# Two-layer transformer: mLSTM mixer, sliding-window attention, gated convolutional feed-forward, per-layer embedding

A Trainium2 kernel in raw Bass, and a series of changes to it. Each change is traced through the code, then its result is given.

Each engine runs its own program, and the programs meet only through counted semaphores. Weights arrive in chunks over two `raw` slots; the scalar engine makes the high part `wH`, the vector engine makes the remainder `wL`, and the tensor engine multiplies both into two alternating PSUM tiles, ordered by `s_raw`, `s_high`, `s_low`, `s_mm` and `s_read`. The stages run through a mixer, an `up`/`down` feed-forward with a three-tap convolution and SiLU gate, and a `ple` embedding stage, for two layers; the second layer's mixer is sliding-window attention over 16 groups. Sums of squares for the norms go through `sq`, or `cv` for `qkv`, and either `sums` on the tensor engine or `acc` on the vector engine. The Pool engine issues loads and stores that wait on the counters of the work that they depend on.

## The inputs

The reference program's inputs, by name, type and shape:

~~~text
x_prompt: float32 [1, 512, 1024]
x_sample: float32 [8, 1, 1024]
p_prompt: float32 [2, 1, 512, 256]
p_sample: float32 [2, 8, 1, 256]
state_mlstm_C: float32 [1, 8, 4, 128, 256]
state_mlstm_n: float32 [1, 8, 4, 128]
state_mlstm_m: float32 [1, 8, 4]
cache_swa_k: float32 [1, 8, 128, 4, 64]
cache_swa_v: float32 [1, 8, 128, 4, 64]
state_conv: float32 [2, 8, 2, 5632]
g_pre_mix: float32 [2, 1024]
g_post_mix: float32 [2, 1024]
g_pre_ffn: float32 [2, 1024]
g_post_ffn: float32 [2, 1024]
g_ple: float32 [2, 1024]
ml_w_in: float32 [1, 1024, 3080]
ml_b_gate: float32 [1, 8]
ml_w_out: float32 [1, 1024, 1024]
sw_w_in: float32 [1, 1024, 1536]
sw_sinks: float32 [1, 16]
sw_w_out: float32 [1, 1024, 1024]
ffn_w_up: float32 [2, 1024, 5632]
ffn_conv_w: float32 [2, 3, 5632]
ffn_conv_b: float32 [2, 5632]
ffn_w_down: float32 [2, 2816, 1024]
ple_w_proj: float32 [2, 256, 1024]
ple_w_gate: float32 [2, 1024, 1024]
~~~

## The kernel

This version passes the check below. Parts that the changes do not touch are left out, as marked.

~~~python
from contextlib import ExitStack
import concourse.bass as bass
from concourse import mybir
F32 = mybir.dt.float32
F32R = mybir.dt.float32r
ALU = mybir.AluOpType
ACT = mybir.ActivationFunctionType
AXX = mybir.AxisListType.X
P = 128
D = 1024
KT = D // P
SEQ, DEC = 512, 8
T = SEQ + DEC
HT = T // 2
NL = 2
EPS = 1e-6
NH, DV = 4, 256
DK_SCALE = float(P) ** -0.5
NB = SEQ // P
HD = 64
NKV, NG = 4, 4
NQ = NKV * NG
QK_SCALE = float(HD) ** -0.5
PAST, WINDOW, THETA = 2048, 128, 10000.0
FT = 22
UP = 2 * FT
DKH = FT // 2
EKT = 2
KMAX = DKH
CW = 3
NEG = -1.0e30
GATE2 = 32
STAGES = [("kv", 13, KT), ("qo", 12, KT), ("mout", KT, KT),
# ... lines 34 to 36 left out
ORDER = [name for name, _, _ in STAGES]
COUNT = {name: n for name, n, _ in STAGES}
DEPTHK = {name: k for name, _, k in STAGES}
# ... lines 40 to 44 left out
XSET = {s: KT * i for i, s in enumerate(["kv", "mout", "up0", "ple0", "qkv", "sout", "up1", "ple1"])}
NORM = {s: i for i, s in enumerate(["kv", "mout", "up0", "down0", "ple0", "qkv",
                                    "sout", "up1", "down1", "ple1"])}
ON_PE = {s: KT * i for i, s in enumerate(["kv", "up0", "ple0", "up1", "ple1"])}
ON_DVE = {s: (KT + 1) * i for i, s in enumerate(["mout", "down0", "qkv", "sout", "down1"])}
COPIED = {s: KT * i for i, s in enumerate(["mout", "down0", "sout", "down1"])}
G_PRE_MIX, G_POST_MIX, G_PRE_FFN, G_POST_FFN, G_PLE = range(5)
C_IDENT, C_ONES, C_CAUSAL, C_PERM, C_BAND = 0, P, 2 * P, 3 * P, 4 * P
C_SEL, C_HOT = 6 * P, 6 * P + NH * P
C_ALL = C_HOT + NH * NH
class Step:
    def __init__(self, i, k, by=2):
        self.i, self.k, self.by = i, k, by
    def __add__(self, n):
        return Step(self.i, self.k + n, self.by)
    def at(self, add=0):
        return self.by * self.i + (self.k + add)
    def pair(self, add=0):
        return self.by // 2 * self.i + (self.k // 2 + add)
class Chain:
    def __init__(self, eng, sem):
        self.eng, self.sem, self.n = eng, sem, 0
    def did(self, ins):
        ins.then_inc(self.sem, 1)
        self.n += 1
    def link(self, ins):
        self.did(ins)
        self.eng.wait_ge(self.sem, self.n)
def static(st):
    return isinstance(st.i, int)
def unroll(stage):
    return 4 if stage[:4] == "down" else 2
# ... lines 77 to 87 left out
def build(nc, g):
    with ExitStack() as ctx:
        def at(name, shape, offset, dt=F32):
            return nc.alloc_sbuf_tensor_at(name, shape, dt, offset=offset)
        def size(shape):
            n = 4
            for s in shape[1:]:
                n *= s
            return (n + 31) // 32 * 32
        class Region:
            def __init__(self, start):
                self.top = start
            def __call__(self, name, shape, dt=F32):
                t = at(name, shape, self.top, dt)
                self.top += size(shape)
                assert self.top <= nc.sbuf_usable_end, (name, self.top - nc.sbuf_usable_end)
                return t
        def sem(name):
            return ctx.enter_context(nc.semaphore(name))
        def psum(name, shape):
            return ctx.enter_context(nc.psum_tensor(name, shape, F32))
# ... lines 109 to 117 left out
        cg = sb("cg", [P, T])
        cv = sb("cv", [P, T])
        sq = sb("sq", [P, 2, T])
        acc = sb("acc", [P, T])
        rstd = sb("rstd", [P, T])
        convw = sb("convw", [P, UP, 4])
        prev = sb("prev", [P, UP, CW - 1, DEC])
        newrows = sb("newrows", [P, UP, 2 + DEC])
        gains = sb("gains", [P, NL, 5, KT])
        const = sb("const", [P, C_ALL])
        eps = sb("eps", [P, 1])
        touch = sb("touch", [P, 1])
        ident = const[:, C_IDENT:C_IDENT + P]
        ones = const[:, C_ONES:C_ONES + P]
        causal = const[:, C_CAUSAL:C_CAUSAL + P]
        perm = const[:, C_PERM:C_PERM + P]
        band = const[:, C_BAND:C_BAND + 2 * P]
        sel = const[0:NH, C_SEL:C_SEL + NH * P].rearrange("k (h m) -> k h m", h=NH)
        hot = const[:, C_HOT:C_HOT + NH * NH].rearrange("p (h m) -> p h m", h=NH)
        arena = sb.top
        y_down = at("y_down", [P, KT, T], xL_at)
        ff = Region(arena)
        hidH = ff("hidH", [P, FT, T], F32R)
        hidL = ff("hidL", [P, FT, T], F32R)
        em = Region(arena)
        pxH = em("pxH", [P, KT, T], F32R)
# ... lines 144 to 201 left out
        s_raw = [sem(f"weights_in{k}") for k in range(2)]
        s_high, s_low = sem("weights_high"), sem("weights_low")
        s_mm, s_read = sem("chunk_done"), sem("tile_read")
        s_eps, s_h = sem("eps_set"), sem("h_ready")
        s_xh, s_xr, s_sq, s_squ = sem("x_high"), sem("x_ready"), sem("squared"), sem("squares_summed")
        s_acc, s_ss, s_root, s_rstd = sem("acc_done"), sem("sum_ready"), sem("root_ready"), sem("rstd_ready")
        s_yc, s_dve, s_act = sem("y_copied"), sem("dve_step"), sem("act_step")
        s_cw, s_pv0, s_ca, s_cc = sem("conv_in"), sem("conv_past"), sem("conv_first"), sem("conv_done")
        s_silu, s_gated, s_hh, s_hid = sem("silu_done"), sem("gated"), sem("hid_high"), sem("hid_ready")
        s_pad, s_p, s_ph, s_pr = sem("pad_zero"), sem("p_in"), sem("p_high"), sem("p_ready")
        s_sig, s_side = sem("sigmoid_done"), sem("side_read")
        s_pleh, s_psq = sem("ple_h"), sem("ple_square")
        s_out = sem("stored")
        s_st, s_nabs, s_ln, s_rows, s_rexp = (sem("state_in"), sem("gate_abs"), sem("gate_ln"),
                                              sem("rows_ready"), sem("rows_exp"))
        s_cols, s_dml, s_wcol, s_bcr = sem("cols_ready"), sem("col_shift"), sem("wcol_ready"), sem("cols_read")
        s_turn, s_trd, s_tra, s_tsr = sem("turned"), sem("turn_read_dve"), sem("turn_read_act"), sem("turn_samples")
        s_mb, s_diag, s_expd, s_score, s_prob = (sem("m_spread"), sem("diag_ready"), sem("decay_ready"),
                                                 sem("scores_ready"), sem("prob_ready"))
# ... lines 221 to 238 left out
        def slot(stage, k):
            return (CHUNK0[stage] + k) % 2
        def pslot(stage, k):
            return (TILE0[stage] + k) % 2
        def halves(ap):
            return ap.rearrange("p (q t) -> p q t", q=2)
        def following(stage):
            i = ORDER.index(stage) + 1
            return ORDER[i] if i < len(ORDER) else None
# ... lines 248 to 269 left out
        def _(pool):
            nc.gpsimd.memset(eps[:], EPS).then_inc(s_eps, 1)
            pool.dma_start(gbias[0:GATE2 + NH, :], g.gate_bias).then_inc(s_gb, 16)
            pool.dma_start(minit[:], g.m_in).then_inc(s_st, 16)
# ... lines 274 to 293 left out
            for b in range(2):
                pool.wait_ge(s_cst[b], 16 * DEC // 2)
            pool.wait_ge(s_out, 16 * stored)
            for layer in range(NL):
                up, down, ple = f"up{layer}", f"down{layer}", f"ple{layer}"
                if layer:
                    pool.wait_ge(s_hid, FT)
                    pool.wait_ge(s_out, 16 * stored)
                pool.dma_start(convw[:], g.convw[layer]).then_inc(s_cw, 16)
                pool.dma_start(prev[:], g.conv_prev[layer]).then_inc(s_cw, 16)
                pool.wait_ge(s_afin if layer == 0 else s_rope, NH + 1 if layer == 0 else 2 + KT)
                nc.gpsimd.memset(u[:, :, 0:2], 0.0).then_inc(s_pad, 1)
                pool.wait_ge(s_hid, FT * (layer + 1))
                pool.dma_start(g.newrows[layer], newrows[:]).then_inc(s_out, 16)
                stored += 1
                pool.wait_ge(s_mm, CHUNK0[ple])
                pool.dma_start(pin[:], g.p[layer]).then_inc(s_p, 16)
                if layer == 0:
                    nc.gpsimd.memset(qpad[:], 0.0).then_inc(s_qz, 1)
                    for dst, src in ((kc[:, :, :, 0:WINDOW], g.kc_in), (vc[:], g.vc_in), (cos_t[:], g.cos_t),
                                     (sin_t[:], g.sin_t), (sinks[:], g.sinks)):
                        pool.dma_start(dst, src).then_inc(s_swc, 16)
                    pool.wait_ge(s_rope, 2 + KT)
                    pool.dma_start(g.k_p, qk[:, 0:2, SEQ - WINDOW:SEQ]).then_inc(s_out, 16)
                    pool.dma_start(g.v_p, vs[:, :, SEQ - WINDOW:SEQ]).then_inc(s_out, 16)
                    pool.wait_ge(s_qp, 1)
                    pool.dma_start(g.k_s, kc[:, :, :, 1:WINDOW + 1]).then_inc(s_out, 16)
                    pool.wait_ge(s_vtr, 3)
                    pool.dma_start(g.v_s[WINDOW - 1], vnew[:]).then_inc(s_out, 16)
                    stored += 4
                    assert stored == STORED_L0
            for k in range(0, KT, 4):
                pool.wait_ge(s_h, 5 * KT + k + 4)
                pool.dma_start(g.y[:, k:k + 4, :], h[:, k:k + 4, :]).then_inc(s_out, 16)
                stored += 1
            pool.wait_ge(s_out, 16 * stored)
        H_AT = {"up0": 0, "ple0": KT, "e0": 2 * KT, "up1": 3 * KT, "ple1": 4 * KT, "e1": 5 * KT}
        def landed(stage, st):
            return 16 * (st.by // 2 * st.i + ((CHUNK0[stage] + st.k) // 2 + 1))
        def turned_to(i):
            if i < NH:
                return ktok[:, :, i, :], ktoks[:, i, :]
            n, half = divmod(i - NH, 2)
            return vtok[:, :, n, half * P:half * P + P], vtoks[:, n, half * P:half * P + P]
        def o_tile(k):
            return kvq[:, NH + k, :]
        @block.scalar
        def _(act):
            chain = Chain(act, s_act)
            def high(stage, st):
                k, c0, n = slot(stage, st.k), CHUNK0[stage], DEPTHK[stage] * P
                act.wait_ge(s_raw[k], landed(stage, st))
                if c0 + st.k >= 2:
                    act.wait_ge(s_mm, st.at(c0 - 1))
                nc.scalar.activation(wH[:, k, 0:n], raw[:, k, 0:n], ACT.Copy).then_inc(s_high, 1)
            def stream(stage, peel, read):
                def at_window(st):
                    if st.k + 1 < COUNT[stage] or not static(st):
                        high(stage, st + 1)
                    elif st.k + 1 == COUNT[stage] and following(stage):
                        high(following(stage), Step(0, 0))
                    read(st + -1)
                windows(act, stage, peel, at_window)
            def second(stage):
                high(stage, Step(0, 1))
            def root(stage, dst):
                if stage in ON_PE:
                    act.wait_ge(s_squ, ON_PE[stage] + KT)
                else:
                    act.wait_ge(s_ss, sorted(ON_DVE.values()).index(ON_DVE[stage]) + 1)
                act.wait_ge(s_eps, 1)
                nc.scalar.activation(halves(dst[:]), sums[:, :, 0:HT], ACT.Sqrt, bias=eps[:, 0:1],
                                     scale=1.0 / D).then_inc(s_root, 1)
            def inputs(stage, dst, layer, norm, hbase, mid=None):
                for k in range(KT):
                    if hbase is not None:
                        act.wait_ge(s_h, hbase + k + 1)
                    act.wait_ge(s_gain, 16)
                    nc.scalar.activation(dst[:, k, :], h[:, k, :], ACT.Copy,
                                         scale=gains[:, layer, norm, k:k + 1]).then_inc(s_xh, 1)
                    if ON_PE[stage] + k >= 2:
                        act.wait_ge(s_squ, ON_PE[stage] + k - 1)
                    nc.scalar.activation(sq[:, k % 2, :], h[:, k, :], ACT.Square).then_inc(s_sq, 1)
            def squares(stage, by):
                def read(st):
                    if by == 2 and st.k % 2 == 0:
                        return
                    o, k = (st.pair, st.k // 2) if by == 2 else (st.at, st.k)
                    act.wait_ge(s_yc, o(COPIED[stage] + 1))
                    if ON_DVE[stage] + k > 0:
                        act.wait_ge(s_acc, o(ON_DVE[stage]))
                    nc.scalar.activation(halves(sq[:, k % 2, :]), tile[pslot(stage, k)][:, :, 0:HT],
                                         ACT.Square).then_inc(s_read, 1)
                return read
            act.wait_ge(s_x, 32)
# ... lines 389 to 392 left out
            def gates(st):
                if static(st) and st.k == 0:
                    act.wait_ge(s_nabs, 1)
                    chain.link(nc.scalar.activation(u[0:NH, 1, 0:T], u[0:NH, 1, 0:T], ACT.Exp))
                    nc.scalar.activation(u[0:NH, 1, 0:T], u[0:NH, 1, 0:T], ACT.Ln, bias=1.0).then_inc(s_ln, 1)
            stream("kv", 1, gates)
            second("qo")
            act.wait_ge(s_rows, 1)
            nc.scalar.activation(erow, brow[:], ACT.Exp, scale=-1.0).then_inc(s_rexp, 1)
            nc.scalar.activation(srow[:], srow[:], ACT.Exp).then_inc(s_rexp, 1)
            for i in range(1, 3 * NH, 2):
                act.wait_ge(s_turn, i + 1)
                nc.scalar.activation(turned_to(i)[0], side[:, 1, :].rearrange("p (b c) -> p b c", b=NB),
                                     ACT.Copy).then_inc(s_tra, 1)
            act.wait_ge(s_dml, 1)
            nc.scalar.activation(wcol[:], wcol[:], ACT.Exp).then_inc(s_wcol, 1)
            stream("qo", 4, lambda st: None)
            second("mout")
            act.wait_ge(s_read, TILE0["mout"])
            for k in range(0, KT, 4):
                nc.scalar.activation(kvq[:, NH + k:NH + k + 4, :], kvq[:, NH + k:NH + k + 4, :],
# ... lines 414 to 429 left out
            for k in range(KT):
                act.wait_ge(s_afin, k // 2 + 2)
                nc.scalar.activation(xH[:, k, :], o_tile(k), ACT.Copy).then_inc(s_xh, 1)
            def feed_forward(layer, mixer, sqs):
                up, down, ple = f"up{layer}", f"down{layer}", f"ple{layer}"
                stream(mixer, 2, squares(mixer, 1))
                second(up)
                root(mixer, cg)
                inputs(up, xH, layer, G_PRE_FFN, 3 * KT * layer)
                root(up, rstd)
                def silu(st):
                    if st.k % 2 == 0:
                        act.wait_ge(s_cc, st.at(UP * layer + 1))
                        nc.scalar.activation(cg[:], cg[:], ACT.Silu).then_inc(s_silu, 1)
                stream(up, 2, silu)
                second(down)
                stream(down, 2, squares(down, 2))
                second(ple)
                root(down, cg)
                inputs(ple, pxH, layer, G_PLE, 3 * KT * layer + KT)
                act.wait_ge(s_p, 16 * (layer + 1))
                nc.scalar.activation(pH[:], pin[:], ACT.Copy).then_inc(s_ph, 1)
                root(ple, rstd)
                def sigmoid(st):
                    act.wait_ge(s_read, st.at(TILE0[ple] + 1))
                    nc.scalar.activation(cg[:], cg[:], ACT.Sigmoid).then_inc(s_sig, 1)
                stream(ple, 2, sigmoid)
            feed_forward(0, "mout", None)
# ... lines 458 to 460 left out
            act.wait_ge(s_const, 16)
            nc.scalar.activation(identR[:], ident, ACT.Copy).then_inc(s_swk, 1)
            nc.scalar.activation(bandR[:], band, ACT.Copy).then_inc(s_swk, 1)
            stream("qkv", 4, lambda st: None)
            second("sout")
# ... lines 466 to 480 left out
            def turn_read(gi):
# ... lines 482 to 485 left out
                nc.scalar.activation(softT[:, gi % 2, 0:2, lo * P:].rearrange("p c (b t) -> p c b t", t=P),
                                     side[:, 0, :].rearrange("p (c b t) -> p c b t", c=2, b=2)[:, :, lo:, :],
                                     ACT.Copy).then_inc(s_tua, 1)
            def att_read(gi):
                n, gp = divmod(gi, 4)
                act.wait_ge(s_pv, gi + 1)
                nc.scalar.activation(att[:, 2 * gp:2 * gp + 2, n * P:n * P + P],
                                     sums[:, gi % 2, 0:2 * P].rearrange("p (c t) -> p c t", c=2),
                                     ACT.Copy).then_inc(s_or, 1)
            groups = 4 * NB
            exps(0)
# ... lines 497 to 502 left out
            att_read(groups - 1)
            act.wait_ge(s_or, groups)
            act.wait_ge(s_satt, 1)
            for k in range(KT):
                nc.scalar.activation(xH[:, k, :], att[:, k, :], ACT.Copy).then_inc(s_xh, 1)
            feed_forward(1, "sout", None)
        @block.tensor
        def _(pe):
# ... lines 511 to 518 left out
            def chunk(stage, st, x, fresh=False, direct=False):
                pe.wait_ge(s_low, st.at(CHUNK0[stage] + 1))
                down = stage[:4] == "down"
                o, k0 = (st.pair, st.k // 2) if down else (st.at, st.k)
                if TILE0[stage] + k0 >= 2 and not (down and st.k % 2):
                    pe.wait_ge(s_read, o(TILE0[stage] - 1))
                out = tile[pslot(stage, k0)]
                part = st.k % 2 if down else 0
                xs = (x[0], x[1], part * DKH) if down else (x[0], x[1], 0)
                if direct and NORM[stage]:
                    pe.wait_ge(s_root, NORM[stage])
                n = DKH if down else KT
                for k in range(n):
                    if fresh:
                        pe.wait_ge(s_xr, XSET[stage] + k + 1)
                    mm = product(stage, st, xs, k, out, k == 0 and part == 0, k == n - 1 and (not down or part == 1))
                    if direct:
                        pe.wait_ge(s_sq, ON_PE[stage] + k + 1)
                        for q in range(2):
                            ms = nc.tensor.matmul(sums[:, q, 0:HT], ones, sq[:, k % 2, q * HT:(q + 1) * HT],
                                                  start=(k == 0), stop=(k == KT - 1))
                        ms.then_inc(s_squ, 1)
                if stage[:3] == "ple":
                    done = KT * int(stage[3]) + st.k
                    if done or not static(st):
                        pe.wait_ge(s_side, st.at(KT * int(stage[3])))
                    if static(st) and st.k == 0:
                        pe.wait_ge(s_pr, int(stage[3]) + 1)
                    s = slot(stage, st.k)
                    for k in range(EKT):
                        w = slice((KT + k) * P, (KT + k + 1) * P)
                        for n, (wt, xt) in enumerate(((wH, pH), (wH, pL), (wL, pH))):
                            for q in range(2):
                                mm = nc.tensor.matmul(side[:, q, 0:HT], wt[:, s, w], xt[:, k, q * HT:(q + 1) * HT],
                                                      start=(k == 0 and n == 0), stop=(k == EKT - 1 and n == 2))
                mm.then_inc(s_mm, 1)
            def chunks(stage, x, fresh=True, direct=False, extra=None, peel=2):
                by = unroll(stage)
                n = COUNT[stage]
                peel += (n - peel) % by
                for c in range(peel):
                    if stage[:4] == "down":
                        pe.wait_ge(s_hid, FT * int(stage[4]) + (DKH if c == 0 else FT))
                    chunk(stage, Step(0, c, by), x, fresh and c == 0, direct and c == 0)
                    if extra:
                        extra(Step(0, c, by))
                with pe.Fori(0, (n - peel) // by) as i:
                    for j in range(by):
                        chunk(stage, Step(i, peel + j, by), x)
                        if extra:
                            extra(Step(i, peel + j, by))
            def sum_acc(stage):
                pe.wait_ge(s_acc, ON_DVE[stage] + KT + 1)
# ... lines 572 to 576 left out
            X = (xH, xL)
            chunks("kv", X, direct=True, peel=3)
            for i in range(3 * NH):
                if i == 0:
                    pe.wait_ge(s_read, TILE0["qo"])
                    pe.wait_ge(s_root, 1)
                if i >= 2:
# ... lines 584 to 601 left out
            chunks("qo", X, fresh=False)
            pe.wait_ge(s_read, TILE0["mout"])
            for b in range(DEC):
                pe.wait_ge(s_vm, b + 1)
# ... lines 606 to 682 left out
            def rotate(st):
                if static(st) and st.k < 3:
                    return
                t = st + -1
                pe.wait_ge(s_read, t.at(TILE0["qkv"] + 1))
                if not static(t) or t.k > 2:
                    pe.wait_ge(s_rotr, t.at(-2))
# ... lines 690 to 695 left out
            for i in range(2):
                if i == 0:
                    pe.wait_ge(s_rope, 2 + KT)
                for b in range(NB):
                    mm = nc.tensor.transpose(side[:, i, b * P:b * P + P], vs[:, i, b * P:b * P + P], ident)
# ... lines 701 to 718 left out
            mm.then_inc(s_spv, 1)
            def window_scores(gi):
                n, gp = divmod(gi, 4)
                lo = 1 if n == 0 else 0
                if gi >= 2:
                    pe.wait_ge(s_soft, gi - 1)
                for i in range(2):
                    nc.tensor.matmul(tile[gi % 2][:, i, :].rearrange("p (c s) -> p c s", c=2)[:, :, lo * P:],
                                     identR[:], bandR[:, lo * P:].unsqueeze(1).to_broadcast([P, 2, (2 - lo) * P]),
                                     start=True, stop=False, skip_group_check=True)
                for half in range(2):
                    for i in range(2):
                        ti = 2 * gp + i
                        r = slice(HD * half, HD * half + HD)
                        mm = nc.tensor.matmul(tile[gi % 2][:, half, i * 2 * P + lo * P:(i + 1) * 2 * P],
                                              qk[r, 2 + ti, n * P:n * P + P],
                                              qk[r, ti // 4, (n - 1 + lo) * P:(n + 1) * P],
                                              start=False, stop=(i == 1), skip_group_check=True)
                mm.then_inc(s_score, 1)
            def turn(gi):
                lo = 1 if gi < 4 else 0
                pe.wait_ge(s_norm, gi + 1)
                if gi >= 1:
                    pe.wait_ge(s_tua, gi)
                    pe.wait_ge(s_tud, gi)
                else:
                    pe.wait_ge(s_satt, 1)
                for c in range(4):
                    for b in range(lo, 2):
                        mm = nc.tensor.transpose(side[:, c // 2, ((c % 2) * 2 + b) * P:((c % 2) * 2 + b + 1) * P],
                                                 soft[:, gi % 2, c, b * P:b * P + P], ident)
                mm.then_inc(s_tu, 1)
            def weigh(gi):
                n, gp = divmod(gi, 4)
                lo = 1 if n == 0 else 0
                pe.wait_ge(s_tua, gi + 1)
                pe.wait_ge(s_tud, gi + 1)
                if gi >= 2:
                    pe.wait_ge(s_or, gi - 1)
                for c in range(4):
                    half, i = divmod(c, 2)
                    ti = 2 * gp + i
                    head = 2 * (ti // 4) + half
                    for b in range(lo, 2):
                        mm = nc.tensor.matmul(sums[HD * half:HD * half + HD, gi % 2, i * P:i * P + P],
                                              vst[:, n - 1 + b, head * HD:head * HD + HD],
                                              softT[:, gi % 2, c, b * P:b * P + P],
                                              start=(b == lo), stop=(b == 1))
                mm.then_inc(s_pv, 1)
            groups = 4 * NB
            pe.wait_ge(s_swk, 2)
            window_scores(0)
            for gi in range(groups):
                if gi + 1 < groups:
                    window_scores(gi + 1)
                turn(gi)
                if gi >= 1:
                    weigh(gi - 1)
            weigh(groups - 1)
            feed_forward(1, "sout")
        @block.vector
        def _(dve):
            chain = Chain(dve, s_dve)
            def low(stage, st):
                k, n = slot(stage, st.k), DEPTHK[stage] * P
                dve.wait_ge(s_high, st.at(CHUNK0[stage] + 1))
                nc.vector.tensor_tensor(wL[:, k, 0:n], raw[:, k, 0:n], wH[:, k, 0:n].bitcast(F32),
                                        ALU.subtract).then_inc(s_low, 1)
            def stream(stage, peel, first, then=None):
                def at_window(st):
                    first(st + -1)
                    if st.k + 1 < COUNT[stage] or not static(st):
                        low(stage, st + 1)
                    elif st.k + 1 == COUNT[stage] and following(stage):
                        low(following(stage), Step(0, 0))
                    if then:
                        then(st + -1)
                windows(dve, stage, peel, at_window)
            def second(stage):
                low(stage, Step(0, 1))
            def one_over(stage, dst):
                dve.wait_ge(s_root, NORM[stage] + 1)
                chain.link(nc.vector.reciprocal(dst[:], dst[:]))
            def x_low(stage, k, xh, xl, layer, norm):
                dve.wait_ge(s_xh, XSET[stage] + k + 1)
                nc.vector.scalar_tensor_tensor(out=xl[:, k, :], in0=h[:, k, :], scalar=gains[:, layer, norm, k:k + 1],
                                               in1=xh[:, k, :].bitcast(F32), op0=ALU.mult, op1=ALU.subtract
                                               ).then_inc(s_xr, 1)
            def residual(post, pre, y, layer, g_post, xh, xl, g_pre):
                one_over(post, cg)
                h0 = 3 * KT * layer + (KT if post[:4] == "down" else 0)
                for k in range(KT):
                    if k:
                        dve.wait_ge(s_h, h0 + k)
                    chain.link(nc.vector.scalar_tensor_tensor(
                        out=cv[:], in0=y[:, k, :], scalar=gains[:, layer, g_post, k:k + 1], in1=cg[:],
                        op0=ALU.mult, op1=ALU.mult))
                    nc.vector.tensor_tensor(h[:, k, :], h[:, k, :], cv[:], ALU.add).then_inc(s_h, 1)
                    if k:
                        x_low(pre, k - 1, xh, xl, layer, g_pre)
                x_low(pre, KT - 1, xh, xl, layer, g_pre)
            def scaled_read(stage, st, dst, rows=P):
                dve.wait_ge(s_mm, st.at(CHUNK0[stage] + 1))
                nc.vector.tensor_tensor(halves(dst), tile[pslot(stage, st.k)][0:rows, :, 0:HT],
                                        halves(rstd[0:rows, :]), ALU.mult).then_inc(s_read, 1)
                dve.wait_ge(s_read, st.at(TILE0[stage] + 1))
            def copied(stage, y, by):
                def mine(st):
                    return by == 1 or st.k % 2 == 1
                def first(st):
                    if mine(st):
                        o, k = (st.pair, st.k // 2) if by == 2 else (st.at, st.k)
                        dve.wait_ge(s_mm, st.at(CHUNK0[stage] + 1))
                        nc.vector.tensor_scalar(
                            y[:, bass.ds(o(), 1), :].rearrange("p o (q t) -> p (o q) t", q=2),
                            tile[pslot(stage, k)][:, :, 0:HT], 1.0, None, ALU.mult).then_inc(s_yc, 1)
                def then(st):
                    if mine(st):
                        o, k = (st.pair, st.k // 2) if by == 2 else (st.at, st.k)
                        dve.wait_ge(s_read, o(TILE0[stage] + 1))
                        dve.wait_ge(s_acc, o(ON_DVE[stage] + 1))
                        nc.vector.tensor_tensor(acc[:], acc[:], sq[:, k % 2, :], ALU.add).then_inc(s_acc, 1)
                return first, then
            def clear_acc():
                nc.vector.memset(acc[:], 0.0).then_inc(s_acc, 1)
# ... lines 844 to 904 left out
            def qo_first(st):
                d = 3 * NH if st.k < NH and static(st) else 0
                scaled_read("qo", st, kvq[:, bass.ds(st.at(d), 1), :].rearrange("p o t -> p (o t)"))
# ... lines 908 to 914 left out
            def mask(b):
                if b >= 2:
                    dve.wait_ge(s_outer, b - 1)
                nc.vector.tensor_scalar(vmask[:, b % 2], vtoks[:], ident[0:DEC, b:b + 1], None, ALU.mult
                                        ).then_inc(s_vm, 1)
# ... lines 920 to 947 left out
            def diag(n):
# ... lines 949 to 951 left out
                nc.vector.scalar_tensor_tensor(
                    out=cg[:, 0:SEQ].rearrange("p (b t) -> p b t", b=NB),
                    in0=sums[:, 0, :].rearrange("p (b t) -> p b t", b=NB), scalar=-1.0,
                    in1=causal.unsqueeze(1).to_broadcast([P, NB, P]), op0=ALU.mult, op1=ALU.add).then_inc(s_diag, 1)
            def weights(n):
                dve.wait_ge(s_expd, n + 1)
# ... lines 958 to 993 left out
            def o_low(k):
                dve.wait_ge(s_xh, XSET["mout"] + k + 1)
                nc.vector.tensor_tensor(xL[:, k, :], o_tile(k), xH[:, k, :].bitcast(F32), ALU.subtract).then_inc(s_xr, 1)
# ... lines 997 to 1007 left out
            def feed_forward(layer, mixer, y):
                up, down, ple = f"up{layer}", f"down{layer}", f"ple{layer}"
                stream(mixer, 2, *copied(mixer, y, 1))
                second(up)
                residual(mixer, up, y, layer, G_POST_MIX, xH, xL, G_PRE_FFN)
                dve.wait_ge(s_cw, 32 * (layer + 1))
                dve.wait_ge(s_pad, layer + 1)
                for j in range(CW - 1):
                    chain.did(nc.vector.tensor_tensor(prev[:, :, j, :], prev[:, :, j, :],
                                                      convw[:, :, j:j + 1].to_broadcast([P, UP, DEC]), ALU.mult))
                dve.wait_ge(s_dve, chain.n)
                chain.link(nc.vector.tensor_tensor(prev[:, :, 0, :], prev[:, :, 0, :], prev[:, :, 1, :], ALU.add))
                one_over(up, rstd)
                def conv(st):
                    r, c = st.k % 2, (cg, cv)[st.k % 2]
                    ur = u[:, r, :]
                    t = bass.ds(st.at(), 1)
                    def w(j):
                        return convw[:, t, j:j + 1].rearrange("p o c -> p (o c)")
                    scaled_read(up, st, ur[:, 2:])
                    nc.vector.tensor_scalar(c[:], ur[:, 2:], w(2), w(3), ALU.mult, ALU.add).then_inc(s_ca, 1)
                    nc.vector.tensor_scalar(newrows[:, t, :].rearrange("p o c -> p (o c)"), ur[:, SEQ:], 1.0, None,
                                            ALU.mult)
                    dve.wait_ge(s_ca, 2 * st.at() + (2 * UP * layer + 1))
                    nc.vector.tensor_tensor(c[:, SEQ:], c[:, SEQ:], prev[:, t, 0, :].rearrange("p o c -> p (o c)"),
                                            ALU.add)
                    nc.vector.scalar_tensor_tensor(out=c[:, 0:SEQ], in0=ur[:, 1:SEQ + 1], scalar=w(1),
                                                   in1=c[:, 0:SEQ], op0=ALU.mult, op1=ALU.add).then_inc(s_ca, 1)
                    dve.wait_ge(s_ca, 2 * st.at() + (2 * UP * layer + 2))
                    nc.vector.scalar_tensor_tensor(out=c[:, 0:SEQ], in0=ur[:, 0:SEQ], scalar=w(0),
                                                   in1=c[:, 0:SEQ], op0=ALU.mult, op1=ALU.add).then_inc(s_cc, 1)
                def gate(st):
                    if st.k % 2 == 0:
                        return
                    p = st.pair
                    dve.wait_ge(s_silu, p(FT * layer + 1))
                    dve.wait_ge(s_cc, st.at(UP * layer + 1))
                    nc.vector.tensor_tensor(cv[:], cg[:], cv[:], ALU.mult).then_inc(s_gated, 1)
                    dve.wait_ge(s_gated, p(FT * layer + 1))
                    hH = hidH[:, bass.ds(p(), 1), :].rearrange("p o t -> p (o t)")
                    hL = hidL[:, bass.ds(p(), 1), :].rearrange("p o t -> p (o t)")
                    nc.vector.tensor_scalar(hH, cv[:], 1.0, None, ALU.mult).then_inc(s_hh, 1)
                    dve.wait_ge(s_hh, p(FT * layer + 1))
                    nc.vector.tensor_tensor(hL, cv[:], hH.bitcast(F32), ALU.subtract).then_inc(s_hid, 1)
                stream(up, 2, conv, gate)
                second(down)
                clear_acc()
                stream(down, 2, *copied(down, y_down, 2))
                second(ple)
                residual(down, ple, y_down, layer, G_POST_FFN, pxH, pxL, G_PLE)
                dve.wait_ge(s_ph, layer + 1)
                nc.vector.tensor_tensor(pL[:], pin[:], pH[:].bitcast(F32), ALU.subtract).then_inc(s_pr, 1)
                if layer + 1 < NL:
                    clear_acc()
                one_over(ple, rstd)
                def embed(st):
                    scaled_read(ple, st, cg[:])
                def add_embed(st):
                    n = KT * layer
                    dve.wait_ge(s_sig, st.at(n + 1))
                    nc.vector.tensor_tensor(halves(cv[:]), halves(cg[:]), side[:, :, 0:HT], ALU.mult).then_inc(s_side, 1)
                    dve.wait_ge(s_side, st.at(n + 1))
                    o = bass.ds(st.at(), 1)
                    ht = h[:, o, :].rearrange("p o t -> p (o t)")
                    nc.vector.tensor_tensor(ht, ht, cv[:], ALU.add).then_inc(s_h, 1)
                    if layer + 1 == NL:
                        return
# ... lines 1075 to 1077 left out
                    nc.vector.tensor_scalar(xh, ht, gain, None, ALU.mult).then_inc(s_xh, 1)
                    nc.vector.tensor_tensor(cv[:], ht, ht, ALU.mult).then_inc(s_psq, 1)
                    dve.wait_ge(s_xh, st.at(XSET["qkv"] + 1))
                    nc.vector.scalar_tensor_tensor(out=xl, in0=ht, scalar=gain, in1=xh.bitcast(F32),
                                                   op0=ALU.mult, op1=ALU.subtract).then_inc(s_xr, 1)
                    dve.wait_ge(s_psq, st.at(1))
                    dve.wait_ge(s_acc, st.at(ON_DVE["qkv"] + 1))
                    nc.vector.tensor_tensor(acc[:], acc[:], cv[:], ALU.add).then_inc(s_acc, 1)
                stream(ple, 2, embed, add_embed)
            feed_forward(0, "mout", y_ml)
# ... lines 1088 to 1091 left out
            def qkv_first(st):
                if static(st) and st.k < 2:
                    scaled_read("qkv", st, vs[:, st.k, :])
                else:
                    scaled_read("qkv", st, u[:, st.k % 2, 0:T])
            def rope(st):
# ... lines 1098 to 1102 left out
                if not static(t) or t.k > 2:
                    dve.wait_ge(s_rope, t.at(-2))
                nc.vector.tensor_tensor(cg[:], u[:, t.k % 2, 0:T], cos_t[:], ALU.mult)
                nc.vector.tensor_tensor(halves(cv[:]), side[:, :, 0:HT], halves(sin_t[:]), ALU.mult).then_inc(s_rotr, 1)
                dve.wait_ge(s_rotr, t.at(-1))
                nc.vector.tensor_tensor(d, cg[:], cv[:], ALU.add).then_inc(s_rope, 1)
            stream("qkv", 4, qkv_first, rope)
            rope(Step(0, COUNT["qkv"]))
# ... lines 1111 to 1116 left out
            nc.vector.tensor_copy(vnew[:], sums[0:DEC, 0, 0:2 * P]).then_inc(s_vtr, 1)
            dve.wait_ge(s_rope, 2 + KT)
            dve.wait_ge(s_qz, 1)
            nc.vector.tensor_copy(kc[:, :, :, WINDOW], qk[:, 0:2, SEQ:T].rearrange("p g b -> p b g"))
# ... lines 1121 to 1197 left out
            for k in range(KT):
                dve.wait_ge(s_xh, XSET["sout"] + k + 1)
                nc.vector.tensor_tensor(xL[:, k, :], att[:, k, :], xH[:, k, :].bitcast(F32), ALU.subtract
                                        ).then_inc(s_xr, 1)
            dve.wait_ge(s_out, 16 * STORED_L0)
            feed_forward(1, "sout", y_sw)
def _weight_chunks(np, w, groups):
    k = w.shape[0] // P
    wide = np.concatenate([w, np.zeros((w.shape[0], 1), w.dtype)], axis=1)
    c = wide[:, np.asarray(groups).reshape(-1)].reshape(k, P, len(groups), P)
    return np.ascontiguousarray(c.transpose(2, 1, 0, 3).reshape(len(groups), P, k * P))
def _features(np, x):
    return np.ascontiguousarray(x.T.reshape(-1, P, x.shape[0]).transpose(1, 0, 2))
def _constants(np):
    c = np.zeros((P, C_ALL), np.float32)
    r = np.arange(P)
    c[:, C_IDENT:C_IDENT + P] = np.eye(P)
    c[:, C_ONES:C_ONES + P] = 1.0
    c[:, C_CAUSAL:C_CAUSAL + P] = np.where(r[None, :] >= r[:, None], 0.0, NEG)
    c[r, C_PERM + (r ^ (HD // 2))] = 1.0
    c[:, C_BAND:C_BAND + P] = np.where(r[None, :] >= r[:, None], 0.0, NEG)
    c[:, C_BAND + P:C_BAND + 2 * P] = np.where(r[None, :] <= r[:, None], 0.0, NEG)
    for n in range(NH):
        c[n, C_SEL + n * P:C_SEL + n * P + P] = 1.0
        c[:, C_HOT + n * NH + n] = 1.0
    half = HD // 2
    inv = np.float32(THETA) ** (-np.arange(half, dtype=np.float32) / np.float32(half))
    pos = np.concatenate([np.arange(SEQ), np.full(DEC, PAST)]).astype(np.float32)
    ang = inv.astype(np.float32)[r % half][:, None] * pos[None, :]
    sign = np.where(r % HD < half, -1.0, 1.0).astype(np.float32)[:, None]
    return c, np.cos(ang).astype(np.float32), (np.sin(ang) * sign).astype(np.float32)
def kernel(**inputs):
# ... lines 1230 to 1272 left out
    data["kc_in"] = np.ascontiguousarray(
        a["cache_swa_k"][0].reshape(DEC, WINDOW, 2, 2, HD).transpose(3, 4, 0, 2, 1).reshape(P, DEC, 2, WINDOW))
    data["vc_in"] = np.ascontiguousarray(a["cache_swa_v"][0].reshape(DEC, WINDOW, NKV * HD).transpose(1, 0, 2))
    data["conv_prev"] = np.ascontiguousarray(
        a["state_conv"].reshape(NL, DEC, CW - 1, 2, FT, P).transpose(0, 5, 4, 3, 2, 1).reshape(NL, P, UP, CW - 1, DEC))
    taps = np.concatenate([a["ffn_conv_w"], a["ffn_conv_b"][:, None]], axis=1)
    data["convw"] = np.ascontiguousarray(
        taps.reshape(NL, CW + 1, 2, FT, P).transpose(0, 4, 3, 2, 1).reshape(NL, P, UP, CW + 1))
    sk = a["sw_sinks"][0]
    groups = [order[4 * gp + 2 * i + half] for gp in range(NQ // 4) for half in range(2) for i in range(2)]
    data["sinks"] = np.ascontiguousarray(np.concatenate(
        [np.broadcast_to(sk[groups], (P, NQ)), np.tile(sk, DEC)[:, None]], axis=1))
    data["const"], data["cos_t"], data["sin_t"] = _constants(np)
    outs = {"y": (P, KT, T), "c_p": (P, NH, DV + 1), "m_all": (NH, 1 + DEC), "k_p": (P, 2, WINDOW),
            "v_p": (P, 2, WINDOW), "newrows": (NL, P, UP, 2 + DEC), "conv_old": (NL, P, UP, DEC),
            "c_s": (DEC, P, NH, DV), "n_s": (P, NH, DEC), "k_s": (P, DEC, 2, WINDOW),
            "v_s": (WINDOW, DEC, NKV * HD)}
    nc = bacc.Bacc("TRN2", target_bir_lowering=False, num_devices=1)
    aps = {k: nc.dram_tensor(f"in_{k}", v.shape, mybir.dt.from_np(v.dtype), kind="ExternalInput").ap()
           for k, v in data.items()}
    aps.update({k: nc.dram_tensor(f"out_{k}", v, F32, kind="ExternalOutput").ap() for k, v in outs.items()})
# ... lines 1294 to 1312 left out
~~~

## The check

Each version is built for the chip and then run in the instruction-level simulator with its race detector on. The run must end, and the outputs must be finite and agree with the reference within bounds. A version can fail by a data race (a PSUM bank conflict among them), a semaphore race, a deadlock, NaN or inf, wrong values, a read of memory that it has not written, or a refusal by the build. The simulator fills memory that was never written with NaN and refuses most reads of bytes that still belong to an earlier tile.

## Change 1, to the kernel above

~~~diff
--- before.py
+++ after.py
@@ -127,6 +127,7 @@
         const = sb("const", [P, C_ALL])
         eps = sb("eps", [P, 1])
         touch = sb("touch", [P, 1])
+        taps = sb("taps", [P, 2, 4])
         ident = const[:, C_IDENT:C_IDENT + P]
         ones = const[:, C_ONES:C_ONES + P]
         causal = const[:, C_CAUSAL:C_CAUSAL + P]
@@ -208,6 +209,7 @@
         s_yc, s_dve, s_act = sem("y_copied"), sem("dve_step"), sem("act_step")
         s_cw, s_pv0, s_ca, s_cc = sem("conv_in"), sem("conv_past"), sem("conv_first"), sem("conv_done")
         s_silu, s_gated, s_hh, s_hid = sem("silu_done"), sem("gated"), sem("hid_high"), sem("hid_ready")
+        s_c1 = sem("conv_second")
         s_pad, s_p, s_ph, s_pr = sem("pad_zero"), sem("p_in"), sem("p_high"), sem("p_ready")
         s_sig, s_side = sem("sigmoid_done"), sem("side_read")
         s_pleh, s_psq = sem("ple_h"), sem("ple_square")
@@ -437,11 +439,25 @@
                 root(mixer, cg)
                 inputs(up, xH, layer, G_PRE_FFN, 3 * KT * layer)
                 root(up, rstd)
-                def silu(st):
-                    if st.k % 2 == 0:
-                        act.wait_ge(s_cc, st.at(UP * layer + 1))
+                def hid_high(p):
+                    act.wait_ge(s_gated, p(FT * layer + 1))
+                    nc.scalar.activation(touch[:], eps[:], ACT.Copy)
+                    nc.scalar.activation(hidH[:, bass.ds(p(), 1), :].rearrange("p o t -> p (o t)"), cv[:],
+                                         ACT.Copy).then_inc(s_hh, 1)
+                def silu_and_tap(st):
+                    r, c = st.k % 2, (cg, cv)[st.k % 2]
+                    if r:
+                        act.wait_ge(s_cc, st.at(UP * layer))
                         nc.scalar.activation(cg[:], cg[:], ACT.Silu).then_inc(s_silu, 1)
-                stream(up, 2, silu)
+                        if not static(st) or st.k > 1:
+                            act.wait_ge(s_hid, st.pair(FT * layer))
+                    elif not static(st) or st.k:
+                        hid_high((st + -1).pair)
+                    act.wait_ge(s_read, st.at(TILE0[up] + 1))
+                    nc.scalar.activation(c[:], u[:, r, 2:], ACT.Identity, bias=taps[:, r, 3:4],
+                                         scale=taps[:, r, 2:3]).then_inc(s_ca, 1)
+                stream(up, 2, silu_and_tap)
+                hid_high(Step(0, UP - 1).pair)
                 second(down)
                 stream(down, 2, squares(down, 2))
                 second(ple)
@@ -768,9 +784,10 @@
             groups = 4 * NB
             pe.wait_ge(s_swk, 2)
             window_scores(0)
+            window_scores(1)
             for gi in range(groups):
-                if gi + 1 < groups:
-                    window_scores(gi + 1)
+                if gi + 2 < groups:
+                    window_scores(gi + 2)
                 turn(gi)
                 if gi >= 1:
                     weigh(gi - 1)
@@ -1018,38 +1035,39 @@
                 dve.wait_ge(s_dve, chain.n)
                 chain.link(nc.vector.tensor_tensor(prev[:, :, 0, :], prev[:, :, 0, :], prev[:, :, 1, :], ALU.add))
                 one_over(up, rstd)
+                def read_up(st):
+                    if not static(st) or st.k > 1:
+                        dve.wait_ge(s_cc, st.at(UP * layer - 1))
+                    nc.vector.tensor_scalar(taps[:, st.k % 2, :], convw[:, bass.ds(st.at(), 1), :]
+                                            .rearrange("p o c -> p (o c)"), 1.0, None, ALU.mult)
+                    scaled_read(up, st, u[:, st.k % 2, 2:])
                 def conv(st):
                     r, c = st.k % 2, (cg, cv)[st.k % 2]
                     ur = u[:, r, :]
                     t = bass.ds(st.at(), 1)
-                    def w(j):
-                        return convw[:, t, j:j + 1].rearrange("p o c -> p (o c)")
-                    scaled_read(up, st, ur[:, 2:])
-                    nc.vector.tensor_scalar(c[:], ur[:, 2:], w(2), w(3), ALU.mult, ALU.add).then_inc(s_ca, 1)
                     nc.vector.tensor_scalar(newrows[:, t, :].rearrange("p o c -> p (o c)"), ur[:, SEQ:], 1.0, None,
                                             ALU.mult)
-                    dve.wait_ge(s_ca, 2 * st.at() + (2 * UP * layer + 1))
+                    dve.wait_ge(s_ca, st.at(UP * layer + 1))
                     nc.vector.tensor_tensor(c[:, SEQ:], c[:, SEQ:], prev[:, t, 0, :].rearrange("p o c -> p (o c)"),
                                             ALU.add)
-                    nc.vector.scalar_tensor_tensor(out=c[:, 0:SEQ], in0=ur[:, 1:SEQ + 1], scalar=w(1),
-                                                   in1=c[:, 0:SEQ], op0=ALU.mult, op1=ALU.add).then_inc(s_ca, 1)
-                    dve.wait_ge(s_ca, 2 * st.at() + (2 * UP * layer + 2))
-                    nc.vector.scalar_tensor_tensor(out=c[:, 0:SEQ], in0=ur[:, 0:SEQ], scalar=w(0),
+                    nc.vector.scalar_tensor_tensor(out=c[:, 0:SEQ], in0=ur[:, 1:SEQ + 1], scalar=taps[:, r, 1:2],
+                                                   in1=c[:, 0:SEQ], op0=ALU.mult, op1=ALU.add).then_inc(s_c1, 1)
+                    if r == 0 and (not static(st) or st.k):
+                        hid_low((st + -1).pair)
+                    dve.wait_ge(s_c1, st.at(UP * layer + 1))
+                    nc.vector.scalar_tensor_tensor(out=c[:, 0:SEQ], in0=ur[:, 0:SEQ], scalar=taps[:, r, 0:1],
                                                    in1=c[:, 0:SEQ], op0=ALU.mult, op1=ALU.add).then_inc(s_cc, 1)
-                def gate(st):
-                    if st.k % 2 == 0:
-                        return
-                    p = st.pair
-                    dve.wait_ge(s_silu, p(FT * layer + 1))
-                    dve.wait_ge(s_cc, st.at(UP * layer + 1))
-                    nc.vector.tensor_tensor(cv[:], cg[:], cv[:], ALU.mult).then_inc(s_gated, 1)
-                    dve.wait_ge(s_gated, p(FT * layer + 1))
+                    if r:
+                        dve.wait_ge(s_silu, st.pair(FT * layer + 1))
+                        dve.wait_ge(s_cc, st.at(UP * layer + 1))
+                        nc.vector.tensor_tensor(cv[:], cg[:], cv[:], ALU.mult).then_inc(s_gated, 1)
+                def hid_low(p):
                     hH = hidH[:, bass.ds(p(), 1), :].rearrange("p o t -> p (o t)")
                     hL = hidL[:, bass.ds(p(), 1), :].rearrange("p o t -> p (o t)")
-                    nc.vector.tensor_scalar(hH, cv[:], 1.0, None, ALU.mult).then_inc(s_hh, 1)
                     dve.wait_ge(s_hh, p(FT * layer + 1))
                     nc.vector.tensor_tensor(hL, cv[:], hH.bitcast(F32), ALU.subtract).then_inc(s_hid, 1)
-                stream(up, 2, conv, gate)
+                stream(up, 2, read_up, conv)
+                hid_low(Step(0, UP - 1).pair)
                 second(down)
                 clear_acc()
                 stream(down, 2, *copied(down, y_down, 2))
~~~

The first convolution tap and the writing of `hidH` move from the vector engine to the scalar engine, with per-window coefficients in `taps`, and `window_scores` runs one group further ahead. Two things are to be checked: whether each rewrite of `cg`, `cv`, `u` and `taps` follows its last read on the other engine, and whether `window_scores(gi + 2)` overwrites `tile[gi % 2]` only after group `gi` is read.

For window w, `read_up` waits until `s_cc` shows windows up to w - 2 finished. In each of those, `conv` had waited on `s_ca`, set by the scalar engine's read of `u` and `taps`, so both engines are done with slot w % 2. Before an even window rewrites `cg`, `hid_high` waits on `s_gated`, set by the product that last reads `cg`. Before an odd window rewrites `cv`, the scalar engine waits on `s_hid`, set by `hid_low`, its last reader. `hid_low` waits on `s_hh`, which the scalar engine issues ahead of the tap `conv` has already waited for, so nothing circles. Even windows 2 to 42 give 21 pairs and the closing calls one more: FT = 22.

`window_scores` keeps its own `pe.wait_ge(s_soft, gi - 1)`. Called for gi + 2 it asks for gi + 1 counts, groups 0 to gi, and group gi is what `tile[gi % 2]` held. Scores through gi + 1 are issued by then, and `turn(gi)`, next in line, waits for that same group on `s_norm`. Calls 0 and 1 use separate tiles; passes 0 to 13 issue 2 to 15, each group once.

Verdict: it passes the check.

Result: the version passed the check.

## Change 2, to the kernel above

This one passes the check and is taken as given; a later change starts from it.

~~~diff
--- before.py
+++ after.py
@@ -321,7 +321,6 @@
                     pool.wait_ge(s_vtr, 3)
                     pool.dma_start(g.v_s[WINDOW - 1], vnew[:]).then_inc(s_out, 16)
                     stored += 4
-                    assert stored == STORED_L0
             for k in range(0, KT, 4):
                 pool.wait_ge(s_h, 5 * KT + k + 4)
                 pool.dma_start(g.y[:, k:k + 4, :], h[:, k:k + 4, :]).then_inc(s_out, 16)
~~~

## Change 3, on top of change 2

~~~diff
--- before.py
+++ after.py
@@ -313,7 +313,7 @@
                     for dst, src in ((kc[:, :, :, 0:WINDOW], g.kc_in), (vc[:], g.vc_in), (cos_t[:], g.cos_t),
                                      (sin_t[:], g.sin_t), (sinks[:], g.sinks)):
                         pool.dma_start(dst, src).then_inc(s_swc, 16)
-                    pool.wait_ge(s_rope, 2 + KT)
+                    pool.wait_ge(s_rope, 1)
                     pool.dma_start(g.k_p, qk[:, 0:2, SEQ - WINDOW:SEQ]).then_inc(s_out, 16)
                     pool.dma_start(g.v_p, vs[:, :, SEQ - WINDOW:SEQ]).then_inc(s_out, 16)
                     pool.wait_ge(s_qp, 1)
~~~

Before the stores to `g.k_p` and `g.v_p`, the wait on `s_rope` is lowered from `2 + KT` to 1. Two things are to be checked: whether `vs[:, :, SEQ - WINDOW:SEQ]` is fully written before its store starts, and whether one increment of `s_rope` means that both tiles of `qk[:, 0:2, SEQ - WINDOW:SEQ]` are written.

`qkv_first` writes `vs[:, st.k, :]` for windows 0 and 1 through `scaled_read`, which ends with a wait on its own `s_read` increment, so the vector engine goes on only when each write is complete. `rotate` returns while `st.k < 3` and takes `t = st + -1`, so window 2 is the first to be rotated, and its add makes the first `s_rope` increment. A count of 1 therefore follows both rows of `vs`.

`rope` ends with one `nc.vector.tensor_tensor(d, cg[:], cv[:], ALU.add).then_inc(s_rope, 1)` per window, and `cg` and `cv` are each one `[P, T]` tile. `window_scores` reads keys at `qk[r, ti // 4, ...]` with `ti` from 0 to 7, so `qk[:, 0:2]` is two such tiles. At count 1 no more than one of them has been written.

The next increment still needs another rotation, two multiplies and an add, and nothing holds the Pool engine for it. Its DMA to `g.k_p` reads columns 384 to 511 of both tiles. The second consists of bytes that no write has yet made `qk`'s, and the simulator refuses that read.

Verdict: it reads memory that it has not written, or goes out of bounds.

Result: the version read memory that it had not written, or went out of bounds.

~~~text
RuntimeError: Attempt to read data for sbuf tensor qk_101 (id: 58) accessed memory that's potentially conflicting with
  - pxH_71 (line 91, 
~~~

## Change 4, to the kernel above

~~~diff
--- before.py
+++ after.py
@@ -1279,9 +1279,8 @@
     data["convw"] = np.ascontiguousarray(
         taps.reshape(NL, CW + 1, 2, FT, P).transpose(0, 4, 3, 2, 1).reshape(NL, P, UP, CW + 1))
     sk = a["sw_sinks"][0]
-    groups = [order[4 * gp + 2 * i + half] for gp in range(NQ // 4) for half in range(2) for i in range(2)]
     data["sinks"] = np.ascontiguousarray(np.concatenate(
-        [np.broadcast_to(sk[groups], (P, NQ)), np.tile(sk, DEC)[:, None]], axis=1))
+        [np.broadcast_to(sk[order], (P, NQ)), np.tile(sk, DEC)[:, None]], axis=1))
     data["const"], data["cos_t"], data["sin_t"] = _constants(np)
     outs = {"y": (P, KT, T), "c_p": (P, NH, DV + 1), "m_all": (NH, 1 + DEC), "k_p": (P, 2, WINDOW),
             "v_p": (P, 2, WINDOW), "newrows": (NL, P, UP, 2 + DEC), "conv_old": (NL, P, UP, DEC),
~~~

The host code now fills the per-head columns of `sinks` in the sequence of `order`, and the list `groups` that permuted them is removed. Two things are to be checked: whether `sk[order]` still supplies `NQ` columns for the shape that the kernel loads, and whether each column's head matches the slot of `soft` that `window_scores` and `weigh` give that head.

`groups` picks positions 0 to 15 of `order` once each, since `4 * gp + 2 * i + half` covers four positions for each of four values of `gp`. `sk[order]` supplies the same heads in another sequence, `np.broadcast_to` accepts it as `(P, NQ)`, and the column from `np.tile(sk, DEC)` is untouched. The shape of 17 columns holds.

`window_scores` writes the scores of query tile `ti = 2 * gp + i` and partition half `half` to `tile[gi % 2][:, half, ...]` at block `i`, which is slot c = 2 * half + i. `weigh` undoes this with `half, i = divmod(c, 2)`. The head in that slot is position 2 * ti + half = 4 * gp + 2 * i + half of `order`, as the removed list says.

Column 4 * gp + c now carries position 4 * gp + 2 * half + i instead. Slots 0 and 3 still agree. Slot 1 (half 0, i 1) needs position 4 * gp + 2 and gets 4 * gp + 1; slot 2 gets the converse. Eight of the 16 heads take another head's sink, so the prompt's attention is wrong, while the decode column is unaffected.

Verdict: it gives wrong values.

Result: the version gave wrong values.

~~~text
output 0 (1, 512, 1024): relative error 8.392e-02 (under 2e-2 is asked for); farthest at (0, 0, 423): -14.272529602050781 for -9.358248710632324
output 1 (8, 1, 1024): relative error 7.252e-06 (under 2e-2 is asked for); farthest at (3, 0, 937): 5.416284084320068 for 5.4152936935424805
output 2 (1, 1, 4, 128, 256): relative error 5.312e-06 (under 2e-2 is asked for); farthest at (0, 0, 3, 10, 23): 9.491851806640625 for 9.491938591003418
output 3 (1, 1, 4, 128): relative error 3.827e-06 (under 2e-2 is asked for); farthest at (0, 0, 2, 37): -0.6972414255142212 for -0.6972144246101379
output 4 (1, 1, 4): relative error 2.286e-06 (under 2e-2 is asked for); farthest at (0, 0, 2): 1.630615234375 for 1.6306195259094238
[cut]
~~~
